# A change to a kernel

A Trainium2 kernel in raw Bass. Each change is traced through the code before it is run; then its result is given, and at the end why.

## The inputs

From the reference program:

~~~python
D_MODEL = 1024
BATCH = 1
SEQ = 512
DEPTH = 2
D_FF = 2816
N_SUB = 3
W_A = D_MODEL // 2
W_B = D_MODEL // 2
H_A = 8
DH_A = W_A // H_A
G_B = 8
DG_B = W_B // G_B
CONV_A = 4
CONV_B = 31
LRU_C = 8.0
W_C = D_MODEL
H_C = 8
DH_C = W_C // H_C
CHUNK = 128
EPS = 1e-6
_first_inputs = first_inputs
_narrow_inputs = first_inputs
GRID_W = 64
CTX_LEN = 256
N_EVEN = (DEPTH + 1) // 2
N_ODD = DEPTH // 2
RWKV_HEAD = 64
RWKV_HEADS = (3 * D_MODEL // 4) // RWKV_HEAD
RWKV_W = RWKV_HEADS * RWKV_HEAD
LORA_W = 64
LORA_A = 64
FOUR_GROUPS = 4
FOUR_W = D_MODEL - RWKV_W
FOUR_GROUP_W = FOUR_W // FOUR_GROUPS
MIX_W = RWKV_W + FOUR_W
N_SHIFT = 3 * RWKV_W + 2 * LORA_W + 2 * LORA_A
EVEN_IN = N_SHIFT + RWKV_W + 2 * FOUR_W
RWKV_GN_EPS = 64e-5
RET_HEADS = 8
RET_HEAD = D_MODEL // RET_HEADS
RET_W = RET_HEADS * RET_HEAD
ODD_IN = 4 * RET_W
RET_CHUNK = 128
ROPE_BASE = 10000.0
_drawn_inputs = setup_inputs
def setup_inputs(seed=0):
    out = dict(first_inputs(seed))
    for name, value in second_inputs(seed + 1).items():
        if name != "x":
            out[name + "_2"] = value
    return out
def setup_inputs(seed=0):
    import zlib
    import numpy as np
    out = dict(_drawn_inputs(seed))
    spreads = {}
    factors = {'ev_w2_2': 7.648,
     'ev_a2_2': 4.03,
     'ev_r_k_2': 3.781,
     'ev_lnx_g_2': 11.574,
     'ev_lnx_b_2': 28.88,
     'norm_post_2': 2.675}
    for name, (base, spread) in spreads.items():
        noise = np.random.default_rng([zlib.crc32(name.encode()), seed]).standard_normal(out[name].shape)
        drawn = base * np.exp(spread * noise) if base else spread * noise
        out[name] = __import__('jax').numpy.asarray(drawn.astype(out[name].dtype))
    for name, factor in factors.items():
        out[name] = (out[name] * factor).astype(out[name].dtype)
    return out
~~~

## The kernel

This version passes the check below. Parts that the changes do not touch are left out, as marked.

~~~python
from contextlib import ExitStack, contextmanager
import numpy as np
import concourse.bass as bass
from concourse import mybir
F32 = mybir.dt.float32
F32R = mybir.dt.float32r
ALU = mybir.AluOpType
ACT = mybir.ActivationFunctionType
AX = mybir.AxisListType
P = 128
D = 1024
DB = D // P
SEQ = 512
CTX = 256
TOK = SEQ + CTX
# ... lines 16 to 23 left out
RB = RW // P
DECAY = float(np.exp(-0.5))
CH = 128
# ... lines 27 to 133 left out
class Weights:
    def __init__(self):
        self.phases, self.total = [], 0
    def add(self, *segments):
        phase, n = [], self.total
# ... lines 139 to 145 left out
        self.total = n
# ... lines 147 to 153 left out
def load_turn(sp, K, seg, i, s):
    for j, source in enumerate(seg.sources):
# ... lines 156 to 159 left out
        sp.dma_start(K.raw[:, first % RAW, 0:src.shape[1], :], src).then_inc(K.landed[first % RAW], 16)
# ... lines 161 to 166 left out
def weights_sp(sp, K, index, ahead=True):
# ... lines 168 to 188 left out
def split_hi(act, K, seg, i, s, j, tiles):
    n, first = seg.base + seg.per * i + j, seg.base + seg.per * s + j
    act.wait_ge(K.landed[first % RAW], landed_value(seg, i, s, j))
# ... lines 192 to 201 left out
def split_next(eng, K, index, split):
    split(eng, K, K.weights.phases[index + 1][0], 0, 0, 0, 8)
def split_all(pool, K, phase, tiles, ahead=0):
# ... lines 205 to 214 left out
def multiply(pe, K, seg, i, s, j, tiles, outs, moving, first=True, last=True, before=None):
# ... lines 216 to 261 left out
def norm_pe(pe, N, K, banks, width, carried=False):
# ... lines 263 to 269 left out
        mm = pe.matmul(banks[c // 4][:, (c % 4) * P:(c % 4 + 1) * P], K.rstd[:, c:c + 1].broadcast_to([P, P]), K.ident,
                       start=True, stop=True)
# ... lines 272 to 275 left out
def norm_dve(dve, N, K, banks, width, carried=False):
# ... lines 277 to 287 left out
def pre_act(act, K, S, mods, carried=False):
# ... lines 289 to 298 left out
def pre_dve(dve, K, S, mods, gain, banks, carried=False):
# ... lines 300 to 333 left out
def post_dve(dve, K, S, mods, gain, res, banks, after_pre=True, pre_count=None, before=None):
# ... lines 335 to 361 left out
def post_pool(pool, K, S, mods, after_pre=True):
# ... lines 363 to 392 left out
        mm = pe.matmul(out[32 * c:32 * c + 32, 0:P], K.ones[:, 0:32], src[:, c * P:(c + 1) * P], start=start, stop=stop)
# ... lines 394 to 396 left out
        mm = pe.matmul(K.sums[:, c * P:(c + 1) * P], K.ident[:, 32 * c:32 * c + 1].broadcast_to([P, P]), K.root[:],
                       start=True, stop=True)
# ... lines 399 to 434 left out
def quick_post_dve(dve, K, S, gate, gain, res, before=None):
# ... lines 436 to 472 left out
        mm = sums_pe(pe, K, bank, S.y[:, b], b == 0, b == DB - 1)
# ... lines 474 to 481 left out
def phase(K, *names, split=True):
    nc = K.nc
    with ExitStack() as ctx:
        S = Names()
        assert len(names) <= K.local_n, len(names)
        for k, name in enumerate(names):
            K.serial += 1
            h = ctx.enter_context(nc.semaphore(f"{name.replace('.', '_')}_{K.serial}", num=K.local0 + k))
            if "." in name:
                group, field = name.split(".")
# ... lines 492 to 494 left out
        S.sb = lambda name, shape, dt=F32: K.sbuf(ctx, name, shape, dt)
        S.psum = lambda name, shape, dt=F32: K.psum(ctx, name, shape, dt)
        if split:
# ... lines 498 to 541 left out
def start_phase(K):
    nc, A = K.nc, K.A
    u0 = K.weights.phases[0][0]
    with phase(K, "const_in", "x_in", "turned", "copied", "x_turned", "x_copied", "silu_ready", "steps",
               "spread", *CARRY_SEMS, *(f"first_landed{i}" for i in range(FIRST_ADA)), split=False) as S:
        S.rows_in = (K.pool_sem("rows_in0"), K.pool_sem("rows_in1"))
# ... lines 548 to 552 left out
        S.y = S.sb("squares", [P, DB, SEQ])
# ... lines 554 to 675 left out
def ffn_phase(K, index, layer, sub, which, carry=True):
# ... lines 677 to 682 left out
    with phase(K, *norm_names("pre"), *norm_names("post"), *SUB_SEMS, *CARRY_SEMS, "silu_ready", "prod_ready",
               "hid_hi", "hid_ready", "steps", "lam_z", split=False) as S:
        S.ada_part = S.psum("ada_part", [P, 2, ADA_W])
        S.ada_cols = K.sums
        S.tp = [S.psum(f"scaled{i}", [P, 512]) for i in range(2)]
# ... lines 688 to 690 left out
        K.sq = S.sb("sq", [P, 2, SEQ])
        K.ssq = S.sb("ssq", [P, SEQ])
        with ExitStack() as c:
            S.h = K.sbuf(c, "h", [P, 2, DB, SEQ], F32R)
        S.y = S.sb("y", [P, DB, SEQ])
# ... lines 696 to 826 left out
def out_pe(pe, K, S, seg, operand, banks_of, ready, done=0):
# ... lines 828 to 832 left out
def out_act(act, K, S, seg, banks_of, width, first_split, quick=None):
# ... lines 834 to 845 left out
def mixer_ab_phase(K, index, layer, sub):
# ... lines 847 to 854 left out
    with phase(K, *norm_names("post"), *SUB_SEMS, *CARRY_SEMS, "gate_ready", "v_ready", "ax_ready", "ag_ready",
               "pads", "conv_b", "conv_a", "steps", "w_in", "gates_ps", "ri_ready", "exp_ready",
               "sq_in", "root_ready", "diag", "conv_ps", "v_copied", "mean_ps", "dev_ready", "dev_sq", "var_ps", "var",
               "std", "inv", "inv_spread", "gn_out", "m_full", "m_hi", "m_ready", split=False) as S:
        K.sq = S.sb("sq", [P, 2, SEQ])
        K.ssq = S.sb("ssq", [P, SEQ])
# ... lines 861 to 881 left out
        S.tp = [S.psum(f"scaled{i}", [P, 512]) for i in range(2)]
# ... lines 883 to 1189 left out
def mixer_c_phase(K, index, layer, sub):
# ... lines 1191 to 1194 left out
    NC = SEQ // CH
    with phase(K, *norm_names("post"), *SUB_SEMS, *CARRY_SEMS, "z_ready", "mean_ps", "mean", "mean_spread",
               "dev_ready", "dev_sq", "var_ps", "std", "inv", "inv_spread", "vn_scaled", "vn_ready", "vt_ps", "vt_ready",
               "ws_ps", "ws_ready", "mix_ps", "m_full", "m_hi", "m_ready", split=False) as S:
        K.sq = S.sb("sq", [P, 2, SEQ])
        K.ssq = S.sb("ssq", [P, SEQ])
        S.ws_in, S.mask_in = K.pool_sem("ws_in"), K.pool_sem("mask_in")
# ... lines 1202 to 1210 left out
        S.y = S.sb("y", [P, DB, SEQ])
# ... lines 1212 to 1217 left out
        S.tp = [S.psum(f"scaled{i}", [P, 512]) for i in range(2)]
# ... lines 1219 to 1222 left out
        with nc.Block() as block:
# ... lines 1224 to 1281 left out
            def _(pe):
# ... lines 1283 to 1305 left out
                def turn_block(b):
# ... lines 1307 to 1311 left out
                    for n in range(NC):
                        mm = pe.transpose(turn(b)[:, n * P:(n + 1) * P], z[:, 0, b, n * CH:(n + 1) * CH], K.ident)
# ... lines 1314 to 1437 left out
        S.h = S.sb("h", [P, 2, DB, TOK], F32R)
# ... lines 1439 to 1550 left out
                    add(i, grid(ul)[:, :, 1:], grid(L)[:, :, :-1], c4[0], None)
                    add(i, uc[:, 1:], C[:, :-1], c2[0], None)
                    add(i, grid(ul)[:, :, :-1], grid(L)[:, :, 1:], c4[1], 1)
                    add(i, uc[:, :-1], C[:, 1:], c2[1], 2)
                    add(i, ul[:, GRID:], L[:, :-GRID], c4[2], 3)
                    add(i, ul[:, :-GRID], L[:, GRID:], c4[3], 5)
                loop(dve, 0, SHIFT_BLOCKS, 4, turn)
PREP = {
    "pe": ["norm", "decay0", "decay1", "rate0", "rate1", "bonus"],
    "act": ["square", "root", "decay0", "decay1", "rate0", "rate1", "wi0", "wi1", "q0", "q1", "w0", "w1"],
    "dve": ["kk", "max", "sum0", "inv", "sum1", "kt0", "kt1", "k0", "k1", "rk", "last0", "r0", "last1", "r1", "bonus"],
    "pool": ["before0", "before1", "kk", "ksum", "bkk0", "b0", "bkk1", "b1", "q0", "q1", "kw0", "kw1"],
}
SUBBLOCK = 32
def even_scan_phase(K, index):
    nc, A, u = K.nc, K.A, K.u
    NCH = TOK // CH
    ORDER = ((4, 5, 0, 1, 2, 3), (5, 4, 3, 2, 1, 0))
    SLOTS, N = 6, SUBBLOCK
    PAIRS, PARTS_M = NCH // 2, CH // N
    SIDES = (slice(0, 64), slice(64, 128))
    HALVES = (SIDES, SIDES[::-1])
    PA, AA, DA, PS, AS, DS = 7, 6, 5, 4, 2, 3
    ROWS = 2 * NCH * 2 * PARTS_M
    HALF = ROWS // 2
    with phase(K, "tables", "zeros", "pp", "pa", "pd", "pq", "omk", "lw", "reset", "low_ps", "low_copied", "low_out0",
               "low_out1", "low_out2", "low_out3", "blank", "low_in", "solving", "solved", "turned", "inverse_out",
               *(f"{n}{d}" for n in ("chunk_ps", "chunk_copied", "chunk_masked", "state_ps", "state_copied", "state_added",
                                     "image_in") for d in range(2)), split=False) as S:
        masks = S.sb("masks", [P, 4, P])
        level = S.sb("level", [P, 2, 64])
        lw = S.sb("lora_w", [P, 4, P])
        omk = S.sb("one_minus_ka", [P, RB])
        flat, flat_c = K.x.rearrange("p b t -> p (b t)"), K.xc.rearrange("p b t -> p (b t)")
        spare = K.raw.rearrange("p s k c -> p (s k c)").rearrange("p (a c) -> p a c", a=2)
        row_of = lambda ap, n: ap[:, n * TOK:(n + 1) * TOK]
        kk, tmp = row_of(flat, 4), row_of(flat_c, 0)
        wi = [row_of(flat_c, 1), S.sb("w_inv", [P, TOK])[:]]
        B = []
        for g in range(3):
            rows = S.sb("q_r_rate", [P, 6, TOK])
            keys = [row_of(flat, 2 * g), row_of(flat, 2 * g + 1)] if g < 2 else [S.sb("keys", [P, TOK])[:] for _ in range(2)]
            B.append(Names(kt=keys, qr=[rows[:, 3 * d:3 * d + 2, :] for d in range(2)],
                           q=[rows[:, 3 * d, :] for d in range(2)], cs=[rows[:, 3 * d + 1, :] for d in range(2)],
                           rate=[rows[:, 3 * d + 2, :] for d in range(2)],
                           wlast=S.sb("w_last", [P, 2, NCH])))
        blank_rows = B[2].q[0][:, 0:516]
        low_half = [spare[:, a, g * 512:(g + 1) * 512].rearrange("p (k h s) -> p k h s", h=2, k=2)
                    for a in range(2) for g in range(2)]
        inst = spare[0:ROWS, 0, 1024:2048].rearrange("p (i j) -> p i j", i=N)
        inst_t = spare[0:ROWS, 1, 0:1024].rearrange("p (i j) -> p i j", i=N)
        strict = spare[0:ROWS, 1, 1024:2048].rearrange("p (i j) -> p i j", i=N)
        outer = S.sb("outer", [P, (N // 2) ** 2])
        U = []
        for d in range(2):
# ... lines 1606 to 1612 stand in the diff
                pa=(S.chunk_ps0, S.chunk_ps1)[d], aa=(S.chunk_copied0, S.chunk_copied1)[d],
                da=(S.chunk_masked0, S.chunk_masked1)[d], ps=(S.state_ps0, S.state_ps1)[d],
                ac=(S.state_copied0, S.state_copied1)[d], ds=(S.state_added0, S.state_added1)[d]))
        prep_bank = S.psum("prep", [P, 2, 512])
        both = [(prep_bank[:, 0, :], LAT), (prep_bank[:, 1, 0:CTX], CON)]
        low_out = (S.low_out0, S.low_out1, S.low_out2, S.low_out3)
        def heads(ap):
            return ap.rearrange("p (a c) -> p a c", a=1).broadcast_to([P, 2, ap.shape[1]])
        def cols(d, k):
            return slice(ORDER[d][k] * CH, (ORDER[d][k] + 1) * CH)
        def total(b, k, signals, extra=0):
            return b * (NCH * signals) + (k * signals + extra)
        def prep(engine, c, name):
            return c * len(PREP[engine]) + (PREP[engine].index(name) + 1)
        def blocks(prepare, invert, begin, step):
            for n in range(NCH * SLOTS):
                prepare(0, n)
            for n in range(NCH * SLOTS):
                invert(0, n)
                if n < 23:
                    prepare(1, n)
            begin()
            for n in range(23, NCH * SLOTS):
                prepare(1, n)
            for b in range(RB):
                for k in range(NCH):
                    def between(slot, b=b, k=k):
# ... lines 1640 to 1645 left out
        def following(b, k):
            if k + 1 < NCH:
                return b, k + 1
            return (b + 1, 0) if b + 1 < RB else None
        with nc.Block() as block:
            @block.sync
            def _(sp):
                sp.dma_start(masks[:], A["masks"].rearrange("m s t -> s m t")).then_inc(S.tables, 16)
                for a in SIDES:
                    sp.dma_start(level[a], A["levels"][10:12, a, a].rearrange("d t s -> t d s")).then_inc(S.tables, 16)
                sp.dma_start(strict, A["strict"].rearrange("p (i j) -> p i j", i=N)).then_inc(S.tables, 16)
                sp.wait_ge(S.zeros, 1)
                def load(b):
                    for d in range(2):
                        for w, name in enumerate(("ev_w2_2", "ev_a2_2")):
                            sp.dma_start(lw[64 * d:64 * d + 64, 2 * d + w, :],
                                         A[name][0, d][:, at(b * P, P)]).then_inc(S.lw, 16)
                def send(c, d):
                    for n in range(PAIRS):
                        pair = d * PAIRS + n
                        sp.wait_ge(S.low_copied, c * (2 * PAIRS) + (pair + 1))
                        sp.dma_start(K.low_dram[d, 2 * n:2 * n + 2, :, 0:CH * CH].rearrange("k h (t s) -> t k h s", t=CH),
                                     low_half[pair % 4]).then_inc(low_out[pair % 4], 16)
                def gather(c):
                    for n, o in enumerate(low_out):
                        sp.wait_ge(o, (c + 1) * (32 if n < 2 else 16))
                    sp.dma_start(inst, diagonal(K.low_dram)).then_inc(S.low_in, 16)
                def scatter(c):
                    sp.wait_ge(S.solved, c + 1)
                    if c == 0:
                        sp.wait_ge(S.blank, 16 * blank.shape[1])
                    else:
                        for V in U:
                            sp.wait_ge(V.image_in, total(c, 0, 64))
                    for d in range(2):
                        sp.dma_start(diagonal(K.inverse_dram[d])[HALF * d:HALF * d + HALF],
                                     inst[HALF * d:HALF * d + HALF]).then_inc(S.inverse_out, 16)
                    sp.wait_ge(S.turned, c + 1)
                    for d in range(2):
                        sp.dma_start(diagonal(K.inverse_dram[1 - d])[HALF * d:HALF * d + HALF],
                                     inst_t[HALF * d:HALF * d + HALF]).then_inc(S.inverse_out, 16)
                    sp.wait_ge(S.inverse_out, c * 64 + 64)
# ... lines 1688 to 1701 stand in the diff
                blank = K.inverse_dram.rearrange("f d k h e -> (f d k h e)").rearrange("(p n e) -> p n e", p=P, e=516)
                for n in range(blank.shape[1]):
                    sp.dma_start(blank[:, n, :], blank_rows).then_inc(S.blank, 16)
                for d in range(2):
                    send(0, d)
                gather(0)
# ... lines 1708 to 1730 stand in the diff
                pool.memset(lw[:], 0.0).then_inc(S.zeros, 1)
                pool.memset(blank_rows, 0.0).then_inc(S.zeros, 2)
                for n, (V, (early, late)) in enumerate(zip(U, HALVES)):
                    pool.wait_ge(S.zeros, 3 + n)
                    pool.memset(V.t[late, :, :, early], 0.0).then_inc(S.zeros, 1)
                def invert(c):
                    base = c * (2 * N - 2)
                    pool.wait_ge(S.low_in, c * 16 + 16)
                    pool.tensor_tensor(inst, inst, strict, ALU.mult).then_inc(S.solving, 1)
                    pool.wait_ge(S.solving, base + 1)
                    pool.memset(inst.rearrange("p i j -> p (i j)")[:, 0:N * N:N + 1], 1.0).then_inc(S.solving, 1)
                    for n in range(1, N - 1):
                        rows, way, shape = slice(n + 1, N), slice(0, n), [ROWS, N - 1 - n, n]
                        part = outer[0:ROWS, 0:(N - 1 - n) * n].rearrange("p (i c) -> p i c", c=n)
                        pool.wait_ge(S.solving, base + 2 * n)
                        pool.tensor_tensor(part, inst[:, rows, n:n + 1].broadcast_to(shape),
                                           inst[:, n:n + 1, way].broadcast_to(shape), ALU.mult).then_inc(S.solving, 1)
                        pool.wait_ge(S.solving, base + 2 * n + 1)
                        pool.tensor_tensor(inst[:, rows, way], inst[:, rows, way], part, ALU.add).then_inc(S.solving, 1)
                    pool.wait_ge(S.solving, base + 2 * N - 2)
                    pool.sem_inc(S.solved, 1)
                def prepare(c):
                    def op(name, out, a, b, alu, *waits):
                        for engine, what in waits:
                            pool.wait_ge({"act": S.pa, "dve": S.pd, "pool": S.pq}[engine], prep(engine, c, what))
                        pool.tensor_tensor(out, a, b, alu).then_inc(S.pq, 1)
                    O = B[c % 3]
# ... lines 1758 to 1776 left out
            def _(pe):
                pe.wait_ge(S.zeros, 1)
                def prepare(c, n):
                    O = B[c % 3]
                    def product(lhs, src, *waits):
                        for sem, value in waits:
# ... lines 1783 to 1785 left out
                        mm.then_inc(S.pp, 1)
                    def lora(p, *waits):
                        product(lw[:, p, :], lambda sl: u[:, 3 * RB + p % 2, sl], *waits)
                    act = lambda name: (S.pa, prep("act", c, name))
# ... lines 1790 to 1799 left out
                    if n == 29:
                        product(K.bd64, lambda sl: tmp[:, sl], act("rate1"), (S.pd, prep("dve", c, "rk")))
                def invert(c, n):
                    O = B[c % 3]
# ... lines 1804 to 1806 left out
                    if n % PAIRS == 0:
                        pe.wait_ge(S.pq, prep("pool", c, f"q{d}"))
                    pe.wait_ge(S.low_copied, c * (2 * PAIRS) + n) if n else pe.wait_ge(S.pd, prep("dve", c, "bonus"))
# ... lines 1810 to 1815 left out
                            mm = pe.matmul(prep_bank[:, h, j * P:(j + 1) * P], lhs, rhs, start=True, stop=True)
                    mm.then_inc(S.low_ps, 1)
                def chunk_parts(where):
                    c, k = where
                    O, buf = B[c % 3], k % 2
                    def take(d):
                        V, way = U[d], cols(d, k)
                        if c or k:
                            pe.wait_ge(V.aa, total(c, k, AA))
                        for h in range(2):
                            hp = slice(64 * h, 64 * h + 64)
                            pe.matmul(V.wide[:, h, 0:2 * P], O.rate[d][hp, way], O.qr[d][hp, :, way], start=True, stop=True)
                    def tokens(d):
                        V, way = U[d], cols(d, k)
                        pe.transpose(V.wide[:, 0, 2 * P:3 * P], u[:, c + 2 * RB, way], K.ident)
                        pe.transpose(V.wide[:, 0, 3 * P:4 * P], O.kt[d][:, way], K.ident)
                        pe.transpose(V.wide[:, 1, 2 * P:3 * P], O.rate[d][:, way], K.ident).then_inc(V.pa, 1)
                    def keys(d):
                        V, way = U[d], cols(d, k)
                        pe.wait_ge(V.da, total(c, k, DA, 1))
                        for h in range(2):
                            hp = slice(64 * h, 64 * h + 64)
                            mm = pe.matmul(V.wide[:, h, 0:2 * P], O.kt[d][hp, way], O.qr[d][hp, :, way], start=True, stop=True)
                        mm.then_inc(V.pa, 1)
                    def cross(d):
                        V = U[d]
                        pe.wait_ge(V.da, total(c, k, DA, 2))
# ... lines 1843 to 1849 stand in the diff
                        V = U[d]
# ... lines 1851 to 1857 stand in the diff
                        V, (early, late) = U[d], HALVES[d]
                        pe.wait_ge(V.da, total(c, k, DA, 4))
                        for h in range(2):
                            for a in SIDES:
                                mm = pe.matmul(V.wide[a, 1, h * 64:h * 64 + 64], V.x[a, h, :], K.ident[a, a],
                                               start=True, stop=True)
                        mm.then_inc(V.pa, 1)
                        for h in range(2):
                            mm = pe.matmul(V.wide[late, 0, h * 64:h * 64 + 64], V.bq[early, h, late], V.x[early, h, :],
                                           start=True, stop=True)
                        mm.then_inc(V.pa, 1)
                    def close(d):
                        V, (early, late) = U[d], HALVES[d]
                        pe.wait_ge(V.aa, total(c, k, AA, 5))
                        pe.wait_ge(V.da, total(c, k, DA, 5))
                        for h in range(2):
                            mm = pe.matmul(V.wide[early, 1, h * 64:h * 64 + 64], V.y[late, h, :], V.t[late, buf, h, late],
                                           start=True, stop=True)
                        mm.then_inc(V.pa, 1)
                    return take, tokens, keys, cross, join, turn, close
                def state_parts(b, k):
                    O, buf = B[b % 3], k % 2
                    def right(d):
                        V, way = U[d], cols(d, k)
                        pe.wait_ge(V.ds, total(b, k, DS)) if k else pe.wait_ge(S.reset, b * 2 + 2)
                        out = V.low[:, 0:P]
                        pe.matmul(out, O.q[d][:, way], V.s[:], start=True, stop=False)
                        for h in range(2):
                            hc = slice(64 * h, 64 * h + 64)
                            mm = pe.matmul(out[:, hc], V.kqr[:, 0, h, :], V.tok[:, buf, 0, hc], start=False, stop=h == 1)
                        mm.then_inc(V.ps, 1)
                    def solve(d):
                        V = U[d]
                        pe.wait_ge(V.ac, total(b, k, AS, 1))
                        pe.wait_ge(V.aa, total(b, k, AA, 6))
                        for h in range(2):
                            hc = slice(64 * h, 64 * h + 64)
                            mm = pe.matmul(V.low[:, P + 64 * h:P + 64 * h + 64], V.t[:, buf, h, :], V.rhs[:, hc],
                                           start=True, stop=True)
                        mm.then_inc(V.ps, 1)
                    def recall(d):
                        V, way = U[d], cols(d, k)
                        pe.wait_ge(V.ac, total(b, k, AS, 2))
                        pe.matmul(V.low[:, 2 * P:3 * P], V.s[:], O.cs[d][:, way], start=True, stop=False)
                    def read(d):
                        V = U[d]
                        out = V.low[:, 2 * P:3 * P]
                        for h in range(2):
                            hc = slice(64 * h, 64 * h + 64)
                            pe.matmul(out[hc, :], V.tok[:, buf, 0, hc], V.kqr[:, 1 + buf, h, :], start=False, stop=False)
                        for h in range(2):
                            hc = slice(64 * h, 64 * h + 64)
                            mm = pe.matmul(out[hc, :], V.sa[:, hc], V.br[:, buf, h, :], start=False, stop=True)
                        mm.then_inc(V.ps, 1)
                    def write(d):
                        V = U[d]
                        out = V.low[:, 3 * P:4 * P]
                        pe.matmul(out, V.tok[:, buf, 1, :], V.tok[:, buf, 0, :], start=True, stop=False)
                        pe.matmul(out, V.tok[:, buf, 2, :], V.sa[:], start=False, stop=True).then_inc(V.ps, 1)
                    return right, solve, recall, read, write
                def ready(c):
                    pe.wait_ge(S.pq, prep("pool", c, "kw1"))
                    pe.wait_ge(S.pd, prep("dve", c, "bonus"))
# ... lines 1921 to 1926 left out
                def step(b, k, between):
# ... lines 1928 to 1931 left out
                    if nxt and k + 1 == NCH:
# ... lines 1933 to 1965 left out
            def _(act):
                def prepare(c, n):
                    O = B[c % 3]
                    def col(name, d):
                        return K.pcol(name, 2 * RB)[:, at(c + d * RB, 1)]
                    def op(out, src, func, *waits, **scaling):
                        for sem, value in waits:
# ... lines 1973 to 1979 left out
                    pe = lambda name: (S.pp, prep("pe", c, name))
                    dve = lambda name: (S.pd, prep("dve", c, name))
                    pool = lambda name: (S.pq, prep("pool", c, name))
                    def power(out, src, sign, *waits):
                        op(out, src, ACT.Exp, *waits, scale=sign * DECAY)
# ... lines 1985 to 1988 left out
                    for d in range(2):
# ... lines 1990 to 1997 left out
                        if n == 25 + d:
                            power(O.cs[d], O.cs[d], -1, (S.pa, prep("act", c, f"wi{d}")))
# ... lines 2000 to 2011 left out
                def chunk_parts(where):
                    c, k = where
                    buf = k % 2
                    def take(d):
                        V = U[d]
                        act.wait_ge(V.pa, total(c, k, PA, 1))
                        act.activation(V.bq[:], V.wide[:, :, 0:P], ACT.Copy).then_inc(V.aa, 1)
                        act.activation(V.tok[:, buf, 0:2, :].rearrange("p n c -> p (n c)"), V.wide[:, 0, 2 * P:4 * P],
                                       ACT.Copy).then_inc(V.aa, 1)
                        act.activation(V.tok[:, buf, 2, :], V.wide[:, 1, 2 * P:3 * P], ACT.Copy).then_inc(V.aa, 1)
                    def turn(d):
                        V, (early, late) = U[d], HALVES[d]
                        act.wait_ge(V.pa, total(c, k, PA, 5))
                        act.activation(V.t[late, buf, :, late], V.wide[late, 1, 0:P].rearrange("p (h t) -> p h t", h=2),
                                       ACT.Copy).then_inc(V.aa, 1)
                        act.wait_ge(V.pa, total(c, k, PA, 6))
                        act.activation(V.y[late], V.wide[late, 0, 0:P].rearrange("p (h t) -> p h t", h=2),
                                       ACT.Copy).then_inc(V.aa, 1)
                    def close(d):
                        V, (early, late) = U[d], HALVES[d]
                        act.wait_ge(V.pa, total(c, k, PA, 7))
                        act.activation(V.t[early, buf, :, late], V.wide[early, 1, 0:P].rearrange("p (h t) -> p h t", h=2),
                                       ACT.Copy, scale=-1.0).then_inc(V.aa, 1)
                    return take, turn, close
                def state_parts(b, k):
                    def right(d):
                        V = U[d]
                        act.wait_ge(V.ps, total(b, k, PS, 1))
                        act.activation(V.rhs[:], V.low[:, 0:P], ACT.Copy).then_inc(V.ac, 1)
                    def solve(d):
                        V = U[d]
                        act.wait_ge(V.ps, total(b, k, PS, 2))
# ... lines 2044 to 2071 left out
            def _(dve):
# ... lines 2073 to 2075 left out
                def prepare(c, n):
                    O = B[c % 3]
                    row = lambda m: u[:, at(c + m * RB, 1), :].rearrange("p a t -> p (a t)")
                    col = lambda name: K.pcol(name, RB)[:, at(c, 1)]
                    act = lambda name: dve.wait_ge(S.pa, prep("act", c, name))
                    own = lambda name: dve.wait_ge(S.pd, prep("dve", c, name))
                    def done(ins):
                        ins.then_inc(S.pd, 1)
                    def sums(d, chunks):
                        act(f"decay{d}")
                        for ch in chunks:
                            way = slice(ch * CH, (ch + 1) * CH)
                            if d:
                                way = slice((ch + 1) * CH - 1, ch * CH - 1 if ch else None, -1)
                            ins = dve.tensor_tensor_scan(O.cs[d][:, way], K.ones, O.q[d][:, way], 0.0,
                                                         ALU.mult, ALU.add)
                        if NCH - 1 in chunks:
                            done(ins)
                    if n == 5:
                        if c:
                            dve.wait_ge(S.pq, c * len(PREP["pool"]))
                            dve.wait_ge(S.pd, prep("dve", c - 1, "bonus"))
# ... lines 2098 to 2101 left out
                    if 9 <= n < 15:
                        own("max")
                        sl = slice((n - 9) * CH, (n - 8) * CH)
# ... lines 2105 to 2109 left out
                    for d in range(2):
# ... lines 2111 to 2116 left out
                        if n == 28 + 2 * d:
                            act(f"w{d}")
                            t = 0 if d else CH - 1
                            done(dve.tensor_copy(O.wlast[:, d, :], O.cs[d].rearrange("p (c t) -> p c t", t=CH)[:, :, t]))
# ... lines 2121 to 2123 left out
                    if n == 26:
                        dve.wait_ge(S.pq, prep("pool", c, "ksum"))
                        done(dve.scalar_tensor_tensor(tmp, tmp, col("r_k"), row(0), ALU.mult, ALU.mult))
                    if n == 32:
                        own("r1")
                        dve.wait_ge(S.pp, prep("pe", c, "bonus"))
                        for ps, sl in both:
                            ins = dve.tensor_tensor(u[:, at(c, 1), sl], ps.rearrange("p (a t) -> p a t", a=1),
                                                    u[:, at(c + 2 * RB, 1), sl], ALU.mult)
                        done(ins)
                def chunk_parts(where):
                    c, k = where
                    buf = k % 2
                    def take(d):
                        V = U[d]
                        dve.wait_ge(V.aa, total(c, k, AA, 3))
                        dve.tensor_tensor(V.br[:, buf], V.wide[:, :, P:2 * P], heads(masks[:, 2 * d + 1, :]),
                                          ALU.mult).then_inc(V.da, 1)
                    def keys(d):
                        V = U[d]
                        tri = masks[:, 2 * d:2 * d + 2, :].rearrange("p q (a t) -> p q a t", a=1).broadcast_to([P, 2, 2, P])
                        dve.wait_ge(V.pa, total(c, k, PA, 2))
                        dve.tensor_tensor(V.kqr[:, 0:2 + buf:1 + buf], V.wide[:, :, 0:2 * P].rearrange("p h (q t) -> p q h t", q=2),
                                          tri, ALU.mult).then_inc(V.da, 1)
                    def cross(d):
                        V = U[d]
                        dve.wait_ge(V.pa, total(c, k, PA, 3))
                        dve.tensor_tensor(V.y[:], V.wide[:, 0, 0:P].rearrange("p (h t) -> p h t", h=2),
                                          heads(level[:, d, :]), ALU.mult).then_inc(V.da, 1)
# ... lines 2153 to 2159 stand in the diff
                        dve.wait_ge(V.pa, total(c, k, PA, 5))
                        dve.tensor_copy(V.t[early, buf, :, early], V.wide[early, 1, 0:P].rearrange(
                            "p (h t) -> p h t", h=2)).then_inc(V.da, 1)
                    return take, keys, cross, join, turn
                def add(b, k, d):
                    O, V, way = B[b % 3], U[d], cols(d, k)
                    ch = ORDER[d][k]
                    dve.wait_ge(V.ps, total(b, k, PS, 4))
                    dve.tensor_tensor(V.s[:], V.s[:], V.low[:, 3 * P:4 * P], ALU.add).then_inc(V.ds, 1)
                    oc = u[:, at(b, 1), way].rearrange("p a t -> p (a t)")
                    dve.tensor_tensor(oc, oc, V.low[:, 2 * P:3 * P], ALU.add).then_inc(V.ds, 1)
                    dve.wait_ge(V.ds, total(b, k, DS, 2))
                    dve.scalar_tensor_tensor(V.s[:], V.s[:], O.wlast[:, d, ch:ch + 1], K.bd64, ALU.mult,
                                             ALU.mult).then_inc(V.ds, 1)
                def clear(b):
                    for d in range(2):
                        dve.memset(U[d].s[:], 0.0).then_inc(S.reset, 1)
                    dve.wait_ge(S.reset, b * 2 + 2)
                def begin():
                    for part in chunk_parts((0, 0)):
                        part(0)
                        part(1)
                def step(b, k, between):
                    nxt = following(b, k)
                    take, keys, cross, join, turn = chunk_parts(nxt) if nxt else (lambda d: None,) * 5
                    if k == 0:
                        if b:
                            for d in range(2):
                                dve.wait_ge(U[d].ds, total(b, 0, DS))
                        clear(b)
                        dve.wait_ge(S.pd, prep("dve", b, "bonus"))
# ... lines 2191 to 2209 left out
def even_out_phase(K, index, layer):
# ... lines 2211 to 2215 left out
    with phase(K, *norm_names("post"), *SUB_SEMS, *CARRY_SEMS, "four_in", "gates_in", "x_in", "tables", "zc_ps", "zc_ready",
# ... lines 2217 to 2223 left out
        S.y = u
        wide = [S.psum(f"lat{i}", [P, 512]) for i in range(4)]
        narrow = [S.psum(f"con{i}", [P, 512]) for i in range(4)]
        pair = lambda i: [(wide[i][:], LAT), (narrow[i][:, 0:CTX], CON)]
# ... lines 2228 to 2230 left out
        with nc.Block() as block:
# ... lines 2232 to 2248 left out
            def _(act):
                for n in range(SPLIT):
                    split_hi(act, K, seg, n, n, 0, DB)
                for t in range(NT):
                    act.wait_ge(S.zc_ps, t + 1)
                    act.activation(zc[:, 512 * t:512 * t + 512], wide[t % 4][:], ACT.Copy).then_inc(S.zc_ready, 1)
# ... lines 2255 to 2276 left out
            def _(pe):
                pe.wait_ge(S.four_in, 32)
                for t in range(NT):
                    if t >= 4:
                        pe.wait_ge(S.zc_ready, t - 3)
                    for j in range(NF):
                        mm = pe.matmul(wide[t % 4][:, 256 * j:256 * j + 256], u[:, F0 + j, t * P:(t + 1) * P], feat[:],
# ... lines 2284 to 2315 left out
                norm_pe(pe, S.post, K, wide[2:4], TOK)
                carry_pe(pe, K, S, wide[0], TOK)
            @block.vector
            def _(dve):
# ... lines 2320 to 2357 left out
                post_dve(dve, K, S, post_mods, K.pcol("norm_post_2", 2 * DB)[:, layer * DB:][:, 0:DB], None,
                         wide[2:4], after_pre=False)
                carry_dve(dve, K, S, wide[0], TOK)
# ... lines 2361 to 2363 left out
def odd_phase(K, index, layer):
# ... lines 2365 to 2369 left out
    NL, NT = SEQ // CH, TOK // CH
    Q, KEY, V, G = range(4)
# ... lines 2372 to 2376 left out
    with phase(K, *norm_names("pre"), *norm_names("post"), *SUB_SEMS, "tables", "logits", "decay_tables", "lg", "steps",
# ... lines 2378 to 2380 left out
        K.sq = S.sb("sq", [P, 2, TOK])
        K.ssq, K.var = S.sb("ssq", [P, SEQ]), S.sb("var", [P, SEQ])
# ... lines 2383 to 2385 left out
        S.y = S.sb("y", [P, DB, SEQ])
# ... lines 2387 to 2419 left out
        with nc.Block() as block:
# ... lines 2421 to 2431 left out
            def _(pool):
                def scale_queries(h):
# ... lines 2434 to 2438 left out
                    one = q[:, h % 2, :].rearrange("p (c t) -> p c t", t=CH)
                    for d in range(2):
                        pool.tensor_tensor(qx[:, d, :].rearrange("p (c t) -> p c t", t=CH), one,
                                           xi[:, d, h:h + 1, :].broadcast_to([P, NL, CH]), ALU.mult).then_inc(S.xi_ready, 1)
# ... lines 2443 to 2449 left out
            def _(act):
                ahead = [(seg, i, j) for seg, i, j, _, _ in chunks] + [(out_seg, n, 0) for n in range(SPLIT)]
                def split(n):
                    seg, i, j = ahead[n]
                    split_hi(act, K, seg, i, i, j, DB)
                def evacuate(h, kind):
# ... lines 2456 to 2475 left out
                    split(n + SPLIT)
# ... lines 2477 to 2506 left out
                for n in range(SPLIT):
                    split(n)
# ... lines 2509 to 2517 left out
                for d in range(2):
                    rows = lg[:, 0, d * HEADS:(d + 1) * HEADS]
                    act.activation(gch[:, d, :], rows, ACT.Exp, scale=float(CH))
# ... lines 2521 to 2559 left out
            def _(pe):
# ... lines 2561 to 2574 left out
                def piece(t, h, c):
                    return t[:, h % 2, c * CH:(c + 1) * CH]
# ... lines 2577 to 2609 left out
                def outputs(h):
# ... lines 2611 to 2613 left out
                    for c in range(NL):
                        out, cs = R[2][:, c * P:(c + 1) * P], slice(c * CH, (c + 1) * CH)
# ... lines 2616 to 2661 left out
            def _(dve):
# ... lines 2663 to 2676 left out
                def scores(h):
# ... lines 2678 to 2680 left out
                    dve.tensor_tensor(sc.rearrange("p (c t) -> p c t", t=CH), R[2].rearrange("p (c t) -> p c t", t=CH),
                                      dmask[:, h:h + 1, :].broadcast_to([P, NL, CH]), ALU.mult).then_inc(S.sc_ready, 1)
# ... lines 2683 to 2756 left out
        K.xc = K.sbuf(ctx, "x_context", [P, DB, CTX])
        K.u = K.sbuf(even, "u", [P, SHIFT_BLOCKS, TOK])
# ... lines 2759 to 2762 left out
def build(nc, A, out):
    with ExitStack() as ctx:
        K = Names(nc=nc, A=A, out=out, serial=0)
# ... lines 2766 to 2771 left out
        K.sbuf, K.psum = sbuf, psum
        sb = lambda name, shape, dt=F32: sbuf(ctx, name, shape, dt)
        sem = lambda name: ctx.enter_context(nc.semaphore(name))
        K.pool_sem = sem
        K.x = sb("x", [P, DB, SEQ])
        K.raw = sb("w_raw", [P, RAW, DB, P])
        K.params = sb("params", [P, len(PARAM_PAGES) * P])
        K.const = sb("const", [P, CONST_W])
        K.mods = sb("mods", [P, 144])
        K.mods2 = sb("mods2", [P, 2, 48])
        K.cact = sb("c_act", [P, 3, DB])
        K.fac = sb("fac", [P, 2, DB])
        K.fac2 = sb("fac2", [P, 2, DB])
        K.rstd = sb("norm_factors", [P, TOK // P])
# ... lines 2786 to 2788 left out
        K.ident, K.ones, K.bd64 = const("ident"), const("ones"), const("bd64")
        K.shift4, K.shift2, K.pos, K.rpos = const("shift4"), const("shift2"), const("pos"), const("rpos")
        K.eps, K.half = const("eps"), const("half")
        def pcol(name, n):
            return K.params[:, PARAM_AT[name]:PARAM_AT[name] + n]
        K.pcol = pcol
# ... lines 2795 to 2797 left out
        K.mod_cols = mod_cols
# ... lines 2799 to 2801 left out
        K.mod2_cols = mod2_cols
        K.x_dram = nc.dram_tensor("x_wait", (P, DB, SEQ), F32, kind="Internal").ap()
        K.xc_dram = nc.dram_tensor("x_context_wait", (P, DB, CTX), F32, kind="Internal").ap()
        K.low_dram = nc.dram_tensor("low_wait", (2, TOK // CH, 2, 4 * (32 * CH + 32)), F32, kind="Internal").ap()
        K.inverse_dram = nc.dram_tensor("inverse_wait", (2, 2, TOK // CH, 2, 4 * (32 * CH + 32)), F32, kind="Internal").ap()
        K.late_dram = nc.dram_tensor("late_wait", (EVEN_BLOCKS - SHIFT_BLOCKS, P, TOK), F32, kind="Internal").ap()
# ... lines 2808 to 2811 left out
        K.norm_buffers = norm_buffers
        K.landed = [sem(f"landed{i}") for i in range(RAW)]
        K.hi_ready, K.lo_ready, K.chunks_done = sem("hi_ready"), sem("lo_ready"), sem("chunks_done")
        K.ada_landed = [sem(f"ada_landed{i}") for i in range(ADA)]
        K.ada_used, K.ada_total = sem("ada_used"), sem("ada_total")
        K.local_n = 60
        local = [nc.alloc_semaphore(name=f"local{i}") for i in range(K.local_n)]
        K.local0 = local[0].num
# ... lines 2820 to 2851 left out
        K.rows = rows
        K.row_loads = sum(len(page) for page in PARAM_PAGES)
# ... lines 2854 to 2859 left out
        K.ada_src = lambda layer, m: ada1(layer, 0)(m)
# ... lines 2861 to 2894 left out
        K.ada_raw = None
# ... lines 2896 to 2930 left out
~~~

## The check

Each version is built for the chip and then run in the instruction-level simulator with its race detector on. The run must end, and the outputs must be finite and agree with the reference within bounds. A version can fail by a data race, a semaphore race, a deadlock, NaN or inf, wrong values, a read of memory that it has not written, or a refusal by the build. The simulator fills memory that was never written with NaN and refuses most reads of bytes that still belong to an earlier tile.

## Change 1, to the kernel above

~~~diff
--- before.py
+++ after.py
@@ -1606,7 +1606,7 @@
             U.append(Names(
                 bq=S.sb("bq", [P, 2, P]), br=S.sb("br", [P, 2, 2, P]), kqr=S.sb("kqr", [P, 3, 2, P]),
                 tok=S.sb("tok", [P, 2, 3, P]), y=S.sb("y", [P, 2, 64]), x=S.sb("x", [P, 2, 64]),
-                t=S.sb("t", [P, 2, 2, P]), image=S.sb("image", [P, 2, 2, 64]),
+                t=S.sb("t", [P, 2, 2, P]), image=S.sb("image", [P, 2, 2, 2, 64]),
                 rhs=S.sb("rhs", [P, P]), sa=S.sb("sa", [P, P]), s=S.sb("state", [P, P]),
                 wide=S.psum(f"chunk{d}", [P, 2, 512]), low=S.psum(f"state{d}", [P, 512]),
                 image_in=(S.image_in0, S.image_in1)[d],
@@ -1688,14 +1688,14 @@
                 def diagonal(dram):
                     flat = dram.rearrange("d k h e -> (d k h e)").rearrange("(n e) -> n e", e=N * CH + N)
                     return flat[:, 0:N * CH].rearrange("n (i s) -> n i s", i=N)[:, :, 0:N]
-                def images(c, k, waits=True):
+                def images(c, k):
                     for d in range(2):
                         V = U[d]
-                        if waits:
-                            sp.wait_ge(V.da, total(c, k, DA))
+                        if c or k >= 2:
+                            sp.wait_ge(V.da, total(c, k, DA, -DA - 1))
                         for a in SIDES:
                             for form in range(2):
-                                sp.dma_start(V.image[a, form], K.inverse_dram[form, d, k, :, 0:CH * CH].rearrange(
+                                sp.dma_start(V.image[a, k % 2, form], K.inverse_dram[form, d, k, :, 0:CH * CH].rearrange(
                                     "h (t s) -> t h s", t=CH)[a, :, a]).then_inc(V.image_in, 16)
                 load(0)
                 sp.wait_ge(S.zeros, 3)
@@ -1708,23 +1708,25 @@
                 sp.wait_ge(S.pp, prep("pe", 0, "rate1"))
                 load(1)
                 scatter(0)
-                images(0, 0, False)
+                images(0, 0)
+                images(0, 1)
+                sp.wait_ge(S.pp, prep("pe", 1, "rate1"))
+                load(2)
                 for b in range(RB):
-                    images(b, 1)
+                    images(b, 2)
                     if b + 1 < RB:
                         send(b + 1, 0)
-                    images(b, 2)
-                    if b + 1 < RB:
                         send(b + 1, 1)
                         gather(b + 1)
-                    if b + 2 < RB:
-                        sp.wait_ge(S.pp, prep("pe", b + 1, "rate1"))
-                        load(b + 2)
                     for k in range(3, NCH):
                         images(b, k)
+                    if b + 3 < RB:
+                        sp.wait_ge(S.pp, prep("pe", b + 2, "rate1"))
+                        load(b + 3)
                     if b + 1 < RB:
                         scatter(b + 1)
                         images(b + 1, 0)
+                        images(b + 1, 1)
                 load_ahead(sp, K, K.weights.phases[index + 1])
             @block.gpsimd
             def _(pool):
@@ -1843,7 +1845,7 @@
                         pe.wait_ge(V.image_in, total(c, k, 64, 64))
                         for h in range(2):
                             for a in SIDES:
-                                mm = pe.matmul(V.wide[a, 0, h * 64:h * 64 + 64], V.bq[a, h, a], V.image[a, 0, h, :],
+                                mm = pe.matmul(V.wide[a, 0, h * 64:h * 64 + 64], V.bq[a, h, a], V.image[a, k % 2, 0, h, :],
                                                start=True, stop=True)
                         mm.then_inc(V.pa, 1)
                     def join(d):
@@ -1851,7 +1853,7 @@
                         pe.wait_ge(V.da, total(c, k, DA, 3))
                         for h in range(2):
                             for a in SIDES:
-                                mm = pe.matmul(V.wide[a, 0, h * 64:h * 64 + 64], V.image[a, 1, h, :], V.y[a, h, :],
+                                mm = pe.matmul(V.wide[a, 0, h * 64:h * 64 + 64], V.image[a, k % 2, 1, h, :], V.y[a, h, :],
                                                start=True, stop=True)
                         mm.then_inc(V.pa, 1)
                     def turn(d):
@@ -2153,7 +2155,7 @@
                     def join(d):
                         V = U[d]
                         dve.wait_ge(V.pa, total(c, k, PA, 4))
-                        dve.tensor_tensor(V.x[:], V.image[:, 0], V.wide[:, 0, 0:P].rearrange("p (h t) -> p h t", h=2),
+                        dve.tensor_tensor(V.x[:], V.image[:, buf, 0], V.wide[:, 0, 0:P].rearrange("p (h t) -> p h t", h=2),
                                           ALU.subtract).then_inc(V.da, 1)
                     def turn(d):
                         V, (early, late) = U[d], HALVES[d]
~~~

### Trace

1. The hunks, in order.
   - H1: `image` grows from `[P, 2, 2, 64]` to `[P, 2, 2, 2, 64]` per direction, 1 KiB to 2 KiB per partition.
   - H2: `images` loses `waits`. It waits `total(c, k, DA, -DA - 1)` on `V.da` only when `c or k >= 2`, and writes slot `k % 2`. `V.image_in` still gets 16 per DMA.
   - H3: the sync queue is reordered. `images(0, 0)` and `images(0, 1)` go back to back, `load(2)` goes ahead of the loop, and `load(b + 3)`, the sends and `images(b + 1, 1)` move.
   - H4, H5: the PE `cross` and `join` read `V.image[a, k % 2, 0 or 1, h, :]`.
   - H6: the DVE `join` reads `V.image[:, buf, 0]`.

2. Shapes and space. `V.image[a, k % 2, form]` is [64, 2, 64], which matches the DRAM view `h (t s) -> t h s` cut to [64, 2, 64]. `V.image[a, s, form, h, :]` is [64, 64] on the same partitions as `V.bq[a, ...]` and `V.y[a, ...]`. `V.image[:, buf, 0]` is [128, 2, 64], against the same shape from PSUM, and `buf = k % 2` is defined in the DVE `chunk_parts`. Growth is 2 KiB in all, and the total cannot be formed from the printed lines. The operands are legal.

3. Is a slot free when it is rewritten? DA = 5 and NCH = 6, so `total(c, k, DA, -6)` = 5(6c+k) - 6 = 5(6c+k-2) + 4.
   - (0,2) waits 4: take, keys, cross and join of chunk (0,0).
   - (0,5) waits 19: join of (0,3).
   - (1,0) waits 24: join of (0,4). (5,5) waits 169: join of chunk index 33.
   
   The DVE `join` is the last reader of the slot. It waits `V.pa` at PA 4, which the PE `join` raises after its reads of form 1, and that comes after the `cross` reads of form 0. NCH is even, so slot parity carries over between blocks. The overwrite is ordered by `sp.wait_ge(V.da, ...)`.

4. Does the DRAM side stay ordered? `scatter(c)` for c > 0 waits `V.image_in` >= `total(c, 0, 64)` = 384c. At that point exactly 6c images of four DMAs each have been issued per direction, since `images(c, 0)` comes after `scatter(c)`. The value is therefore the full sum of everything issued, and all reads of the old inverses have ended. This closes.

5. Loads of `lw`. `load(2)` waits `S.pp` at `prep("pe", 1, "rate1")`, the last lora product of block 1 in the `PREP` order. `load(b + 3)` waits rate1 of b+2. With RB = 6 (768 / 128), b = 0, 1, 2 load 3, 4, 5, so blocks 0 to 5 are each loaded once. No product of the older weights remains, because rate1 comes after decay0, decay1 and rate0 on the PE.

6. Can the new order hang?
   - Prologue: after `images(0, 0)` and `images(0, 1)` the queue waits for rate1 of block 1. In `blocks`, the PE reaches `prepare(1, n)` partly before `begin()` and partly after. `begin()` needs image (0,0), already issued. Block 1 needs `load(1)`, issued before `scatter(0)`. No cycle.
   - Loop, b = 0: `images(0, 2)` needs only join of (0,0). Then come both sends, the gather and images 3, 4, 5. In the old order image 3 also followed both sends and the gather, so the sends gate it no more than before.
   - `load(3)` waits rate1 of block 2, and `scatter(1)` follows it. The PE needs image (1,0) only in the chunk taken at k = 5. Bonus, which comes after rate1 in the list, is at n = 29, and with SLOTS = 6 that belongs to k = 4 if `between` runs the slots in order. The body of `between` is left out. The printed lines show no cycle.
   - `images(1, 1)` waits join of (0,5), which needs image (0,5), already issued. The last block skips the sends, loads and scatter.

7. Does the arrival semaphore still name the right image? The PE waits in `cross`: `pe.wait_ge(V.image_in, total(c, k, 64, 64))`, which is 64(6c+k+1). Each `images` call puts four DMAs of 16 per direction on that one semaphore. Before the change, `images(0, 1)` waited `V.da` >= 5. The DVE reaches that only after the PE has passed its wait of 64, so at most one image of a direction was in flight.

   Now `images(0, 0)` and `images(0, 1)` have no wait of either direction between them, since `c or k >= 2` is false for both. For d = 0, eight DMAs are in flight, worth 128 on `image_in0`. The PE wait for chunk (0,0) is 64. Can increments from the second image help meet it? The Trainium skill's DMA page says that completion is not FIFO on an issuing engine. It also says that two DMAs in flight on one semaphore let the later one's early engine completions fill the count of the earlier. So 64 can consist of, say, 48 from image (0,0) and 16 from image (0,1), while one quarter of slot 0 has not landed.

8. Is there another wait that orders them? `scatter(0)` ends in `sp.wait_ge(S.inverse_out, c * 64 + 64)`, which is ahead of both images. The d = 1 DMAs lie between the two d = 0 groups, but issue order is no completion order. In `cross` of chunk (0,0), the DA 2 wait does not cover the image DMAs. Nothing closes it.

9. A middle trip: `images(0, 4)` waits 14 on `V.da`, the join of chunk (0,2). That proves images 0 to 2 consumed but not image 3. Image 3 was issued after join of (0,1), and nothing proves it landed. The PE wait for chunk (0,3) is 256. With images 0 to 2 worth 192, the last 64 can come from image 3 or image 4. At the last trip, (5,4) and (5,5) have the same relation. Neighbouring images of a block that are issued with no `gather` between them share the fault, and the last image of a block is counted without a rival, because `scatter` or the end follows it.

10. Form of the failure. The wait values are multiples of 64, but different sets of increments can meet them. The reads in `cross`, `join` and the DVE `join` are then not ordered after the slot's writes, which is a data race as a consequence. The shared count is the cause, and it is open as soon as (0,0) and (0,1) are issued together, before any matmul reads the slot.

11. Weighing. Slot reuse, DRAM reuse, weight loads, shapes and queue order hold on the printed lines. The remaining fault is one completion semaphore per direction for two slots in flight. It is present on every schedule at the first pair of images. The values might come out right in a simulated run, but the race detector is on, and a wait that several increments can satisfy is what it should report. The forecast is a semaphore race on `image_in0` or `image_in1`, with an unordered image read as the next likeliest report.

Verdict before the run: it fails with a semaphore race (chance of passing: 9 in 100).

### Result

The version failed with a semaphore race.

~~~text
SemaphoreRace: SP (I-13907) increments semaphore 144:image_in0_445 from 64 to 80 and is not ordered after PE (I-15445)'s wait for it >= 64, which can be met by SP (I-13899) (incremented it to 16), SP (I-13900) (incremented it to 32), SP (I-13901) (incremented it to 48), SP (I-13902) (incremented it to 64) and also by SP (I-13900) (incremented it to 32), SP (I-13901) (incremented it to 48), SP (I-13902) (incremented it to 64) and this update: on hardware the wait may pass after either.
~~~

## Trying a fix

Step 7 found this: on `image_in0_445`, the update 64 to 80 by SP (I-13907) belongs to `images(0, 1)`; PE (I-15445)'s wait for 64 is `cross` of chunk (0,0). A repair must give each slot its own count, including in `scatter`.

~~~diff
--- before.py
+++ after.py
@@ -1577,5 +1577,5 @@
                "low_out1", "low_out2", "low_out3", "blank", "low_in", "solving", "solved", "turned", "inverse_out",
                *(f"{n}{d}" for n in ("chunk_ps", "chunk_copied", "chunk_masked", "state_ps", "state_copied", "state_added",
-                                     "image_in") for d in range(2)), split=False) as S:
+                                     "image_in", "image_odd") for d in range(2)), split=False) as S:
         masks = S.sb("masks", [P, 4, P])
         level = S.sb("level", [P, 2, 64])
@@ -1610,5 +1610,5 @@
                 rhs=S.sb("rhs", [P, P]), sa=S.sb("sa", [P, P]), s=S.sb("state", [P, P]),
                 wide=S.psum(f"chunk{d}", [P, 2, 512]), low=S.psum(f"state{d}", [P, 512]),
-                image_in=(S.image_in0, S.image_in1)[d],
+                image_in=((S.image_in0, S.image_odd0), (S.image_in1, S.image_odd1))[d],
                 pa=(S.chunk_ps0, S.chunk_ps1)[d], aa=(S.chunk_copied0, S.chunk_copied1)[d],
                 da=(S.chunk_masked0, S.chunk_masked1)[d], ps=(S.state_ps0, S.state_ps1)[d],
@@ -1677,5 +1677,6 @@
                     else:
                         for V in U:
-                            sp.wait_ge(V.image_in, total(c, 0, 64))
+                            for arrived in V.image_in:
+                                sp.wait_ge(arrived, c * (PAIRS * 64))
                     for d in range(2):
                         sp.dma_start(diagonal(K.inverse_dram[d])[HALF * d:HALF * d + HALF],
@@ -1697,5 +1698,5 @@
                             for form in range(2):
                                 sp.dma_start(V.image[a, k % 2, form], K.inverse_dram[form, d, k, :, 0:CH * CH].rearrange(
-                                    "h (t s) -> t h s", t=CH)[a, :, a]).then_inc(V.image_in, 16)
+                                    "h (t s) -> t h s", t=CH)[a, :, a]).then_inc(V.image_in[k % 2], 16)
                 load(0)
                 sp.wait_ge(S.zeros, 3)
@@ -1843,5 +1844,5 @@
                         V = U[d]
                         pe.wait_ge(V.da, total(c, k, DA, 2))
-                        pe.wait_ge(V.image_in, total(c, k, 64, 64))
+                        pe.wait_ge(V.image_in[k % 2], c * (PAIRS * 64) + (k // 2 * 64 + 64))
                         for h in range(2):
                             for a in SIDES:
~~~

Each slot receives `PAIRS` images per block, so `cross` waits 64(3c + k // 2 + 1) and `scatter` 192c on both counts. The next image of a slot follows `join` of its previous one, and so the PE wait. Two more semaphores make 37 names, within `K.local_n` of 60. The remaining risks are a left-out use of `V.image_in` and a hang in the reordered sync queue, which depends on the left-out body of `between`. Chance of passing: 85 in 100.

The patched version passed the check.

The run confirms that separate counts remove the race, and that the reordered sync queue does not hang in the simulator; the patched version was not run on a chip. The patch cures the fault and keeps both slots and the overlap, at the cost of two semaphores. No hunk was tested alone. "A repair must give each slot its own count" is too strong: waiting for each image's full count before issuing the next would also do, with less overlap.

## Why change 1 failed

Rule, from the message and the Trainium skill's DMA page: DMAs in flight on one semaphore can fill each other's count, and completion is not FIFO. The page reports stale partitions measured on trn2, so a chip could compute with an image that has not fully landed (not run here).

Before the change, `sp.wait_ge(V.da, total(c, k, DA))` held each next image until the DVE had finished the chunk before it, after the PE's wait.

The trace in hindsight. The forecast was right. Step 7 decided it, and the message shows the pair of images that it names. Steps 3, 4 and 5 hold as well: the waits of 4, 19, 24 and 169 on `V.da`, 384c in `scatter` for the failing version, and loads 3 to 5.

Step 6 rested on the left-out body of `between`. The patched version keeps the queue order, slot reuse and loads of the failing one, so its pass settles those doubts for the simulator: no deadlock, no slot overwritten early, no space refusal. The data race that step 10 derives was not reported. It has the same cause, and the repair removes it too.

To carry over. When a change lets two loads be in flight on one semaphore, as when a buffer gains a second slot, take each wait for at least a count and each increment that it should not count. The increment must be ordered after the wait, or after the increments that the wait counts. A semaphore per slot does this where the next load of a slot follows the wait for its previous one. Then recount every wait on the semaphores, including the one that guards the source memory.
